# A change to a kernel

A Trainium2 kernel in raw Bass. Each change is traced through the code before it is run; then its result is given, and at the end why.

## The inputs

From the reference program:

~~~python
D_MODEL = 1024
BATCH = 1
SEQ = 512
DEPTH = 2
N_MIXERS = 3
GRID_W = 64
EPS = 1e-6
N_HEADS = 16
HEAD_DIM = D_MODEL // N_HEADS
N_KV_HEADS = 4
Q_BLOCK = 128
ROPE_THETA = 10000.0
HY_ORDER = 2
HY_EMB_DIM = 33
HY_FILTER_WIDTH = 64
HY_FAST_DECAY = 0.3
HY_SLOW_DECAY = 1.5
HY_TARGET = 1e-2
S5_GROUP = 16
S5_GROUPS = D_MODEL // S5_GROUP
S5_STATE = 64
S5_DT_MIN = 1e-3
S5_DT_MAX = 1e-1
D_FF = 2816
DEPTH_2 = 1
HEAD_DIM_2 = 64
N_HEADS_SWA = D_MODEL // (2 * HEAD_DIM_2)
N_KV_SWA = max(1, N_HEADS_SWA // 4)
N_HEADS_FOX = D_MODEL // (2 * HEAD_DIM_2)
WINDOW = 128
BLOCK = 128
D_FF_2 = ((8 * D_MODEL // 3 + 127) // 128) * 128
CONV_WIDTH = 3
NEG = -1e30
Q_A = N_HEADS_SWA * HEAD_DIM_2
KV_A = N_KV_SWA * HEAD_DIM_2
Q_B = N_HEADS_FOX * HEAD_DIM_2
F_B = N_HEADS_FOX
D_IN = Q_A + 2 * KV_A + 3 * Q_B + F_B
D_MIX = Q_A + Q_B
_drawn_inputs = setup_inputs
def setup_inputs(seed=0):
    out = dict(first_inputs(seed))
    for name, value in second_inputs(seed + 1).items():
        if name != "x":
            out[name + "_2"] = value
    return out
def setup_inputs(seed=0):
    import zlib
    import numpy as np
    out = dict(_drawn_inputs(seed))
    spreads = {}
    factors = {'norm1_g': 4.119,
     'norm2_g': 6.176,
     'final_g': 2.676,
     'attn_q_gain': 8.0,
     'attn_k_gain': 8.0,
     'hy_conv_b': 4.703,
     'hy_f_b1': 4.968,
     'hy_f_b2': 3.024,
     'hy_f_freq': 8.0,
     'ffn_conv_b': 8.0,
     'g_attn_2': 6.253,
     'sinks_2': 198.89,
     'g_mlp_2': 3.548,
     'conv_b_2': 8.0}
    for name, (base, spread) in spreads.items():
        noise = np.random.default_rng([zlib.crc32(name.encode()), seed]).standard_normal(out[name].shape)
        drawn = base * np.exp(spread * noise) if base else spread * noise
        out[name] = __import__('jax').numpy.asarray(drawn.astype(out[name].dtype))
    for name, factor in factors.items():
        out[name] = (out[name] * factor).astype(out[name].dtype)
    return out
~~~

## The kernel

This version passes the check below. Parts that the changes do not touch are left out, as marked.

~~~python
import math
import concourse.bass as bass
import numpy as np
from concourse import mybir
from concourse.alu_op_type import AluOpType as ALU
F32 = mybir.dt.float32
F32R = mybir.dt.float32r
ACT = mybir.ActivationFunctionType
AX = mybir.AxisListType
P = 128
L = 512
D = 1024
KT = D // P
LT = L // P
# ... lines 15 to 28 left out
ORDERS = 2
EMB = 33
FW = 64
# ... lines 32 to 51 left out
VECTOR_ROWS = _at
PT_TILES = -(-VECTOR_ROWS // P)
# ... lines 54 to 77 left out
    both = np.concatenate([per_channel, per_channel], axis=0)
# ... lines 79 to 98 left out
def build_program(nc, A, C, out):
    CONST0 = 16512
    X0 = CONST0 + 8192
    HH0 = X0 + KT * L * 4
    HL0 = HH0 + KT * L * 4
    UNIT = 2 * KT * P
    RAW0 = HL0 + KT * L * 4
    HI0 = RAW0 + 2 * UNIT * 4
    LO0 = HI0 + 2 * UNIT * 4
    AREA = LO0 + 2 * UNIT * 4
# ... lines 109 to 111 left out
    def at(name, offset, shape, dt=F32):
        return nc.alloc_sbuf_tensor_at(name, shape, dt, offset=offset)
    def sizeof(shape):
        return 4 * int(np.prod(shape[1:]))
    def region(start, *wanted):
        made = []
        for name, shape, dt in wanted:
            made.append(at(name, start, shape, dt))
            start += (sizeof(shape) + 31) // 32 * 32
            assert start <= TOP, name
        return made
    (ident, ones, eps_col, vec, mod, gsc, silu_c, head_mean, swap_m, gain_cols, fcols, rms_cols, rstd_cols,
     mxs, nmx, sums, recs, es, bf_col, sink_b, nrm_cols) = region(
        CONST0,
        ("ident", [P, P], F32), ("ones_col", [P, 2], F32), ("eps_col", [P, 1], F32),
        ("vec", [P, VECTOR_ROWS], F32), ("mod", [P, 3, 6 * KT], F32), ("gsc", [P, 3, 2, KT], F32),
        ("silu_c", [P, 2, KT], F32), ("head_mean", [P, 2], F32), ("swap_m", [P, P], F32),
        ("gain_cols", [P, 2], F32), ("fcols", [FW, 3], F32), ("rms_cols", [P, 2, 8], F32),
# ... lines 130 to 132 left out
    x = at("x_res", X0, [P, KT, L])
    hh = at("h_hi", HH0, [P, KT, L], F32R)
    hl = at("h_lo", HL0, [P, KT, L], F32R)
    raw = [at(f"w_raw{i}", RAW0 + i * UNIT * 4, [P, UNIT]) for i in range(2)]
    whi = [at(f"w_hi{i}", HI0 + i * UNIT * 4, [P, UNIT], F32R) for i in range(2)]
    wlo = [at(f"w_lo{i}", LO0 + i * UNIT * 4, [P, UNIT], F32R) for i in range(2)]
    ada_raw = [at(f"ada_raw{i}", ADA0 + i * TRIPLE * 4, [P, TRIPLE]) for i in range(2)]
# ... lines 140 to 154 stand in the diff
        ("dif_h", [P, LT, 512], F32R), ("dif_l", [P, LT, 512], F32R))
    assert AREA + 65536 <= ADA0
    arg, turns = region(AREA + 32768, ("sin_arg", [FW, L], F32), ("sin_turns", [FW, L], F32))
    x_rows = at("x_rows", HH0, [P, LT, D])
    NORM0 = AREA + 57344
    nsq, nt1, nacc = region(NORM0, ("norm_sq", [P, 2, 512], F32), ("norm_t", [P, 2, 512], F32),
                            ("norm_sum", [P, 512], F32))
    assert NORM0 + 10240 <= ADA0
    qh, kh, vh, rope, qsq, qf, qt = region(
        AREA, ("q_heads", [HD, HEADS, L], F32), ("k_heads", [HD, KV_HEADS, L], F32),
        ("v_rows", [P, LT, KV_HEADS * HD], F32), ("rope_sb", [P, 2, L], F32),
        ("q_sq", [P, 2, 512], F32), ("q_f", [P, 2, 512], F32), ("q_t", [P, 2, 512], F32))
    rx, = region(AREA + 61440, ("head_factors", [P, 2, 512], F32))
    assert AREA + 65536 <= ADA0
    probs1, = region(AREA + 45056, ("probs1", [P, 2, 512], F32))
    probsT1, = region(AREA + 49152, ("probsT1", [P, 2, LT, 512], F32))
    hid_h, hid_l, fc, fs, fh = region(
        AREA, ("hid_h", [P, FH, L], F32R), ("hid_l", [P, FH, L], F32R), ("conv_g", [P, 2, L], F32),
# ... lines 173 to 198 left out
    raw_done, hi_done, used = sem("raw_done"), sem("hi_done"), sem("units_used")
    ada_in = [sem("ada_in0"), sem("ada_in1")]
    ada_st, ada_mm, ada_ev = sem("ada_steps"), sem("ada_columns"), sem("ada_mods")
    prep = sems("prep", "small vecs consts x trans cols silu")
    sn = sems("sin", "pe chain act")
    fl = sems("filt", "in fb fbused fa as_ pm nmm nrec nbt nrow phi plo mhi mlo sp ev st")
    xs = sems("xload", "in pe ev")
    def load(sp, r, it, parts):
        if r >= 2:
            sp.wait_ge(raw_done, r - 1 + 2 * it)
        for dst, src in parts(raw[r % 2]):
            sp.dma_start(dst, src).then_inc(raw_in[r % 2], 16)
    def split_hi(act, r, s, it, n):
        act.wait_ge(raw_in[r % 2], 32 * (r // 2 + 1) + 32 * it)
        if s >= 2:
            act.wait_ge(used, s - 1 + 2 * it)
        nc.scalar.activation(whi[s % 2][:, :n], raw[r % 2][:, :n], ACT.Copy).then_inc(hi_done, 1)
    def split_lo(dve, r, s, it, n):
        dve.wait_ge(hi_done, s + 1 + 2 * it)
        nc.vector.tensor_tensor(wlo[s % 2][:, :n], raw[r % 2][:, :n], whi[s % 2][:, :n].bitcast(F32),
                                ALU.subtract).then_inc(raw_done, 1)
    def three_pass(out_ap, lhs, rhs, first, last, check=True):
# ... lines 221 to 234 left out
    def split_ahead(eng, split, n_units, r0, s0, n_el, nxt, body, take=2):
# ... lines 236 to 243 left out
    ring = {}
# ... lines 245 to 252 left out
        ring[name] = (r_at, s_at, n_el, units)
# ... lines 254 to 256 left out
        src = w.rearrange("(k p) n -> p k n", p=P)
# ... lines 258 to 266 left out
        src = w[half * FH * P:(half + 1) * FH * P, :].rearrange("(k p) n -> p k n", p=P)
# ... lines 268 to 305 left out
    def ada_step(dve, T, c, it):
        dve.wait_ge(ada_in[c % 2], 16 * (4 * T + c // 2 + 1) + 16 * it)
        dve.wait_ge(ada_st, 9 * T + 1 + c + 2 * it)
        which = T // 4
        s = silu_c[:, which, c:c + 1] if isinstance(it, int) else silu_c[:, which, bass.ds(c + 2 * it, 1)]
        nc.vector.scalar_tensor_tensor(ada_acc[:], ada_raw[c % 2][:], s, ada_acc[:], ALU.mult, ALU.add)\
          .then_inc(ada_st, 1)
    def ada_columns(pe, T):
        pe.wait_ge(ada_st, 9 * T + 9)
        for i in range(3 * KT):
            last = nc.tensor.matmul(bank[6][:, i:i + 1], ada_acc[:, i * P:(i + 1) * P], ones[:, 0:1], start=True, stop=True)
        last.then_inc(ada_mm, 1)
    def ada_mods(dve, T):
# ... lines 319 to 324 left out
        nc.vector.tensor_tensor(m, bank[6][:, 0:3 * KT], vec[:, bias:bias + 3 * KT], ALU.add).then_inc(ada_ev, 1)
        dve.wait_ge(ada_ev, 2 * T + 1)
        nc.vector.scalar_tensor_tensor(gsc[:, b, h, :], m[:, KT:2 * KT], 1.0, vec[:, gain:gain + KT],
                                       ALU.add, ALU.mult).then_inc(ada_ev, 1)
    vec_pieces = []
    for name, n in VECTORS:
# ... lines 331 to 335 left out
        while done < n:
            g = COL[name] + done
            take = min(n - done, P - g % P)
            vec_pieces.append((vec_raw[g % P:g % P + take, g // P, :], rows[done:done + take, :]))
# ... lines 340 to 343 left out
    SMALL = [(ident[:], C["identity"]), (head_mean[:], C["head_mean"]), (swap_m[:], C["swap"]),
# ... lines 345 to 348 left out
    FIRST = [(zt[:], C["pos_t"]), (fw1[:], A["hy_f_w1"][0]), (fw2[:], A["hy_f_w2"][0]),
             (fcols[:, 0:1], column("hy_f_b1")), (fcols[:, 1:2], column("hy_f_b2")), (fcols[:, 2:3], column("hy_f_freq"))]
    FILT = [(fw3[:], A["hy_f_w3"][0]), (decay[:], C["decay"].rearrange("(t p) d -> p t d", p=P))]
    def table_parts(table, part):
        src = C[table][part].rearrange("(t p) k -> p t k", p=P)
        def parts(slot):
            v = slot[:].rearrange("p (t k) -> p t k", t=LT)
# ... lines 356 to 375 stand in the diff
    def prep_pe(pe):
        pe.wait_ge(prep["vecs"], 16 * len(vec_pieces))
        pe.wait_ge(prep["consts"], 16 * len(SMALL))
        for t in range(PT_TILES):
            n = min(P, VECTOR_ROWS - t * P)
            last = nc.tensor.transpose(bank[6 + t // 4][:, (t % 4) * P:(t % 4) * P + n], vec_raw[0:n, t, :], ident[0:n, 0:n])
        last.then_inc(prep["trans"], 1)
    def silu_act(act):
        act.wait_ge(prep["cols"], 2)
        nc.scalar.activation(silu_c[:].rearrange("p a k -> p (a k)"), vec[:, COL["c"]:COL["c"] + 2 * KT], ACT.Silu)\
          .then_inc(prep["silu"], 1)
    def sin_pe(pe):
        pe.wait_ge(prep["small"], 16 * len(FIRST))
        nc.tensor.matmul(bank[0][0:FW, :], fw1[:], zt[:], start=True, stop=True).then_inc(sn["pe"], 1)
        pe.wait_ge(sn["act"], 1)
        nc.tensor.matmul(bank[1][0:FW, :], fw2[:], a1[:], start=True, stop=True).then_inc(sn["pe"], 1)
    def sin_dve(dve):
        n = 0
        for i in range(2):
            dve.wait_ge(sn["pe"], i + 1)
            for step in range(6):
                if n:
                    dve.wait_ge(sn["chain"], n)
                if step == 0:
                    if i:
                        dve.wait_ge(sn["act"], i)
                    ins = nc.vector.tensor_scalar(arg[:], bank[i][0:FW, :], fcols[:, i:i + 1], fcols[:, 2:3], ALU.add, ALU.mult)
# ... lines 403 to 414 left out
    def sin_act(act):
        for i, dst in enumerate((a1, a2)):
            act.wait_ge(sn["chain"], 6 * (i + 1))
            nc.scalar.activation(dst[:], arg[:], ACT.Sin).then_inc(sn["act"], 1)
    fl_st = [sem("filt_stored0"), sem("filt_stored1")]
    GROUPS = 2 * ORDERS
    tab_done = sem("tk_tables")
    def tables_act(act, name, hi):
        r0 = ring[name][0]
        for part in range(2):
            act.wait_ge(raw_in[(r0 + part) % 2], 32 * ((r0 + part) // 2 + 1))
            nc.scalar.activation(hi[:, part], raw[(r0 + part) % 2][:].rearrange("p (t k) -> p t k", t=LT), ACT.Copy)\
              .then_inc(tab_done, 1)
    def tables_dve(dve, name, hi, lo, before):
        r0 = ring[name][0]
        for part in range(2):
            dve.wait_ge(tab_done, before + part + 1)
            nc.vector.tensor_tensor(lo[:, part], raw[(r0 + part) % 2][:].rearrange("p (t k) -> p t k", t=LT),
                                    hi[:, part].bitcast(F32), ALU.subtract).then_inc(raw_done, 1)
    def filt_mm(pe, n):
# ... lines 435 to 441 left out
        ins.then_inc(fl["fb"], 1)
    def norm_mm(pe, n):
        pe.wait_ge(fl["fa"], n + 1)
        if n >= LT and n % LT == 0:
            pe.wait_ge(fl["nrec"], 2 * (n // LT))
        for b in range(4):
            ins = nc.tensor.matmul(bank[7][:, b:b + 1], asum[:, n % 2, b * P:(b + 1) * P], ones[:, 0:1],
                                   start=(n % LT == 0 and b == 0), stop=(n % LT == LT - 1), skip_group_check=True)
        ins.then_inc(fl["nmm"], 1)
    def norm_row_mm(pe, g):
# ... lines 452 to 454 left out
        for b in range(4):
            ins = nc.tensor.transpose(bank[6][:, b * P:(b + 1) * P], nrm_cols[:, b:b + 1].broadcast_to([P, P]), ident[:])
        ins.then_inc(fl["nbt"], 1)
    def spectra_mm(pe, g, part, k):
        e = 8 * g + 4 * part + k
        if e >= 2:
            pe.wait_ge(fl["ev"], e - 1)
        src = ((sum_h, sum_l), (dif_h, dif_l))[part]
        for t in range(LT):
            if k == 0:
                pe.wait_ge(fl["mlo" if part else "plo"], LT * g + t + 1)
            ks = slice(k * P, (k + 1) * P)
            ins = three_pass(bank[4 + e % 2][:], (tk_h[:, part, t, ks], tk_l[:, part, t, ks]),
                             (src[0][:, t], src[1][:, t]), t == 0, t == LT - 1)
        ins.then_inc(fl["sp"], 1)
    def filter_pe(pe):
        pe.wait_ge(sn["act"], 2)
# ... lines 472 to 487 stand in the diff
        chain = [0]
        step = sem("filt_zero_row")
        def fb(n):
            g, t = divmod(n, LT)
            dve.wait_ge(fl["fb"], n + 1)
            if n >= 2:
                dve.wait_ge(fl["pm"], n - 1)
                dve.wait_ge(fl["as_"], n - 1)
            dec = decay[:, t, (g % 2) * 512:(g % 2) * 512 + 512]
            nc.vector.tensor_tensor(fwd[:, n % 2], bank[2 * (n % 2)][:], dec, ALU.mult)
            ins = nc.vector.tensor_tensor(bwd[:, n % 2], bank[2 * (n % 2) + 1][:], dec, ALU.mult)
            if t == 0:
                ins.then_inc(step, 1)
                chain[0] += 1
                dve.wait_ge(step, chain[0])
                ins = nc.vector.memset(bwd[0:1, n % 2, :], 0.0)
            ins.then_inc(fl["fbused"], 1)
        def asum_(n):
            dve.wait_ge(fl["as_"], n + 1)
            if n >= 2:
                dve.wait_ge(fl["nmm"], n - 1)
            nc.vector.tensor_tensor(asum[:, n % 2], afwd[:], abwd[:], ALU.add).then_inc(fl["fa"], 1)
        def lo(n, part):
            dve.wait_ge(fl["mhi" if part else "phi"], n + 1)
            src, h, l_ = ((sum_f, sum_h, sum_l), (dif_f, dif_h, dif_l))[part]
            nc.vector.tensor_tensor(l_[:, n % LT], src[:, n % LT], h[:, n % LT].bitcast(F32), ALU.subtract)\
              .then_inc(fl["mlo" if part else "plo"], 1)
# ... lines 515 to 519 left out
        def ev(g, part, k):
            e = 8 * g + 4 * part + k
            dve.wait_ge(fl["sp"], e + 1)
            dve.wait_ge(fl["nrow"], g + 1)
            if e >= 2:
                dve.wait_ge(fl_st[e % 2], 16 * (e // 2))
            nc.vector.tensor_tensor(spec_out[:, e % 2], bank[4 + e % 2][:], rn_row[:], ALU.mult).then_inc(fl["ev"], 1)
        dve.wait_ge(fl["in"], 32)
        for n in range(LT):
# ... lines 529 to 538 stand in the diff
            m = LT * (g + 1)
            more = g + 1 < GROUPS
# ... lines 541 to 572 stand in the diff
            if n:
                act.wait_ge(fl["fa"], n)
            nc.scalar.activation(afwd[:], fwd[:, n % 2], ACT.Abs)
            nc.scalar.activation(abwd[:], bwd[:, n % 2], ACT.Abs).then_inc(fl["as_"], 1)
        def hi(n, part):
            act.wait_ge(fl["pm"], n + 1)
            if n >= LT:
# ... lines 580 to 589 stand in the diff
            act.wait_ge(fl["nbt"], g + 1)
            if g:
                act.wait_ge(fl["ev"], 8 * g)
            nc.scalar.activation(rn_row[:], bank[6][:], ACT.Copy).then_inc(fl["nrow"], 1)
            if g + 1 < GROUPS:
                for t in range(LT):
# ... lines 596 to 598 left out
    def filter_pool(pool):
        for n in range(GROUPS * LT):
# ... lines 601 to 605 left out
            nc.gpsimd.tensor_tensor(sum_f[:, t], fwd[:, n % 2], bwd[:, n % 2], ALU.add)
            nc.gpsimd.tensor_tensor(dif_f[:, t], fwd[:, n % 2], bwd[:, n % 2], ALU.subtract).then_inc(fl["pm"], 1)
# ... lines 608 to 610 left out
    def filter_sp(sp):
        for e in range(8 * GROUPS):
            g, part, k = e // 8, e // 4 % 2, e % 4
            o, dh = divmod(g, 2)
            sp.wait_ge(fl["ev"], e + 1)
            sp.dma_start(spectra[o, 2 * dh:2 * dh + 2, :, k, part, :].rearrange("q p c -> p q c"),
                         spec_out[:, e % 2].rearrange("p (q c) -> p q c", q=2)).then_inc(fl_st[e % 2], 16)
    def xload_sp(sp):
        sp.wait_ge(fl["fbused"], GROUPS * LT)
        sp.dma_start(x_rows[:], A["x"][0].rearrange("(t p) d -> p t d", p=P)).then_inc(xs["in"], 16)
    def xload_pe(pe):
        pe.wait_ge(xs["in"], 16)
        for k in range(KT):
            if k >= 4:
                pe.wait_ge(xs["ev"], k - 3)
# ... lines 626 to 637 stand in the diff
    class Norm:
        def __init__(self, ready, scale, shift, mods, nxt=None):
            self.s = norm_sems
            self.late = (ring[nxt][0] + 1, ring[nxt][1] + 1, ring[nxt][2]) if nxt else None
            self.ready, self.scale, self.shift, self.mods = ready, scale, shift, mods
            self.a, self.b, self.m = KT * norm_count["norms"], norm_count["norms"], KT * norm_count["modulated"]
# ... lines 644 to 656 stand in the diff
              .then_inc(s["rt"], 1)
            if self.late:
                r, su, n_el = self.late
                split_hi(act, r, su, 0, n_el)
            if self.shift is not None:
# ... lines 662 to 676 stand in the diff
                nc.gpsimd.tensor_tensor(wlo[su % 2][:, :n_el], raw[r % 2][:, :n_el], whi[su % 2][:, :n_el].bitcast(F32),
                                        ALU.subtract).then_inc(raw_done, 1)
        def pe(self, pe):
            s = self.s
            pe.wait_ge(s["ac"], ADDS * (self.b + 1))
            for t, src in enumerate((nacc, nsq[:, 0], nsq[:, 1])):
                if t:
                    pe.wait_ge(s["sq"], self.a + KT - 2 + t)
                for b in range(LT):
                    ins = nc.tensor.matmul(bank[7][:, b:b + 1], src[:, b * P:(b + 1) * P], ones[:, 0:1],
                                           start=(t == 0 and b == 0), stop=(t == 2), skip_group_check=True)
            ins.then_inc(s["st"], 1)
            pe.wait_ge(s["rc"], self.b + 1)
            for b in range(LT):
                ins = nc.tensor.transpose(bank[6][:, b * P:(b + 1) * P], rstd_cols[:, 0, b:b + 1].broadcast_to([P, P]), ident[:])
            ins.then_inc(s["bc"], 1)
        def dve(self, dve):
# ... lines 694 to 699 left out
            dve.wait_ge(self.ready[0], self.ready[1] + KT)
            for t in range(KT + 1):
# ... lines 702 to 711 left out
                if t >= 1:
                    dve.wait_ge(s["hi"], self.m + t)
                    nc.vector.scalar_tensor_tensor(hl[:, t - 1], nt1[:, (t - 1) % 2], self.shift(t - 1),
                                                   hh[:, t - 1].bitcast(F32), ALU.add, ALU.subtract).then_inc(s["lo"], 1)
            if self.late:
                dve.wait_ge(raw_done, self.late[0] + 1)
    def mod_norm(ready, b, h, nxt=None):
        return Norm(ready, lambda t: gsc[:, b, h, t:t + 1],
                    lambda t: mod[:, b, h * 3 * KT + t:h * 3 * KT + t + 1], 2 * (2 * b + h) + 2, nxt)
# ... lines 721 to 725 left out
    rp_in, qk = sem("rope_in"), sems("qk", "h0 qf st sw t rt rc rx bc done vd rot")
    NQK = 2 * 5
    qkv_r, qkv_s = ring["qkv"][0], ring["qkv"][1]
# ... lines 729 to 739 left out
    def project_pair(pe, s, dsts, ready):
        w = slot_w(s)
        for k in range(KT):
            pe.wait_ge(ready[0], ready[1] + k + 1)
# ... lines 744 to 757 left out
    def qkv_pe(pe, norm):
        def stat(T):
# ... lines 760 to 765 left out
            ins.then_inc(qk["st"], 1)
# ... lines 767 to 775 left out
rx[:, T % 2, b * P:(b + 1) * P], ident[:])
            ins.then_inc(qk["bc"], 1)
        for i in range(6):
            pe.wait_ge(raw_done, qkv_r + i + 1)
            if i < 5:
                for h in range(2):
# ... lines 782 to 788 left out
                    elif T > 1:
                        project(qkv_s + i, h, bank[T % 4][:]).then_inc(used if h else qk["h0"], 1)
# ... lines 791 to 812 left out
    def qkv_act(act, splits):
        def tile_in(T):
            if T % 2:
                act.wait_ge(used, qkv_s + T // 2 + 1)
            else:
                act.wait_ge(qk["h0"], T // 2 + 1)
            if T >= 2:
                act.wait_ge(qk["st"], T - 1)
# ... lines 821 to 824 left out
        def root(T):
            act.wait_ge(qk["st"], T + 1)
# ... lines 827 to 836 left out
        act.wait_ge(used, qkv_s + 6)
# ... lines 838 to 840 left out
    def qkv_dve(dve, splits):
# ... lines 842 to 848 left out
        def rotate(T):
# ... lines 850 to 855 left out
            nc.vector.tensor_tensor(qt[:, T % 2], qt[:, T % 2], qf[:, T % 2], ALU.add).then_inc(qk["rot"], 1)
# ... lines 857 to 877 left out
    class Attend:
# ... lines 879 to 885 left out
        def last(self, t):
# ... lines 887 to 933 left out
        def act(self, act, extra=None):
            s, steps = self.s, self.steps
            def move(i):
                h, t = steps[i]
                act.wait_ge(s["tr"], self.i0 + i + 1)
                if h >= 2:
                    act.wait_ge(s["o"], self.h0 + h - 1)
                n = self.width(t) // P
                nc.scalar.activation(self.probsT[:, h % 2, 0:n, t * P:(t + 1) * P],
                                     bank[3 + i % 2][:, 0:n * P].rearrange("p (k q) -> p k q", k=n), ACT.Copy).then_inc(s["pt"], 1)
            def heads_out(j):
                act.wait_ge(s["o"], self.h0 + 2 * j + 2)
                nc.scalar.activation(hh[:, self.tile0 + j], bank[5][:], ACT.Copy).then_inc(s["oh"], 1)
            for i, (h, t) in enumerate(steps):
                act.wait_ge(s["nm"], self.i0 + i + 1)
                if i >= 2:
                    act.wait_ge(s["tr"], self.i0 + i - 1)
                w = self.width(t)
                if self.kind == "alibi":
                    nc.scalar.activation(es[:, i % 4:i % 4 + 1], sink_b[:, h:h + 1], ACT.Exp, bias=nmx[:, i % 4:i % 4 + 1])
                    src, sc = biased[:, i % 2, 0:w], 1.0
                else:
                    src, sc = bank[i % 3][:, 0:w], SCALE
                nc.scalar.activation(self.probs[:, i % 2, 0:w], src, ACT.Exp, bias=nmx[:, i % 4:i % 4 + 1], scale=sc,
                                     accum_out=sums[:, i % 4:i % 4 + 1]).then_inc(s["ex"], 1)
                if i >= 1:
                    move(i - 1)
                if i % LT == 2 and i // LT >= 2 and i // LT % 2 == 0:
                    heads_out(i // LT // 2 - 1)
            move(len(steps) - 1)
            heads_out(self.heads // 2 - 1)
# ... lines 965 to 1022 left out
    class Back:
# ... lines 1024 to 1030 left out
        def pe(self, pe):
            for i in range(4):
                pe.wait_ge(raw_done, self.r0 + i + 1)
# ... lines 1034 to 1045 left out
        def dve(self, dve, split):
            for i in range(4):
                for h in range(2):
# ... lines 1049 to 1053 left out
                    nc.vector.scalar_tensor_tensor(x[:, m], bank[m % 4][:], gate(self.b, 0, m, 0, 0), x[:, m],
                                                   ALU.mult, ALU.add).then_inc(self.s["x"], 1)
        def act(self, act, split):
            for i in range(4):
                split(i)
    class Ffn:
        def __init__(self, b, w_up, w_down, norm, conv_w, conv_b, gate_off, both, nxt, T):
            self.s = sems(f"ffn{b}", "t0 a1 cv cg sl hd hi hl dn xd")
# ... lines 1062 to 1076 left out
        def pe(self, pe):
            s = self.s
            for half in (0, 1):
                r0, s0 = self.up[half][0:2]
                def up(c, it, half=half, r0=r0, s0=s0, gated=False):
                    U = FH * half + c
                    pe.wait_ge(raw_done, r0 + c + 1 + 2 * it)
# ... lines 1084 to 1104 left out
                def down(c, it, half=half, r0=r0, s0=s0):
                    V = KT * half + c
                    pe.wait_ge(raw_done, r0 + c + 1 + 2 * it)
# ... lines 1108 to 1119 left out
        def act(self, act):
            s = self.s
            for half in (0, 1):
                r0, s0, n_el, n = self.up[half]
                def up(c, it, half=half, s0=s0):
                    U = FH * half + c
                    p = U % 2
                    act.wait_ge(s["t0"], U + 1 + 2 * it)
                    g = self.cols(half, c, it, "g")
                    mid = g[2] if self.both else g[1]
                    nc.scalar.activation(fc[:, p], bank[2 * p][:], ACT.Identity, bias=g[3], scale=mid).then_inc(s["a1"], 1)
                    act.wait_ge(used, s0 + c + 1 + 2 * it)
                    if self.both:
                        v = self.cols(half, c, it, "v")
                        nc.scalar.activation(fv[:, p], bank[2 * p + 1][:], ACT.Identity, bias=v[3], scale=v[2]).then_inc(s["a1"], 1)
                    act.wait_ge(s["cg"], U + 1 + 2 * it)
                    nc.scalar.activation(fs[:, p], fc[:, p], ACT.Silu).then_inc(s["sl"], 1)
                    act.wait_ge(s["hd"], U + 1 + 2 * it)
                    nc.scalar.activation(tile_of(hid_h, c, it, 2), fh[:, p], ACT.Copy).then_inc(s["hi"], 1)
                act.preload_act_table(ACT.Silu)
                split_ahead(act, split_hi, n, r0, s0, n_el, self.dn[half][0:3], up)
                nxt = self.up[1][0:3] if half == 0 else self.nxt
                r0, s0, n_el, n = self.dn[half]
                split_ahead(act, split_hi, n, r0, s0, n_el, nxt, lambda c, it: None, 2 - half)
        def cols(self, half, c, it, which):
# ... lines 1145 to 1149 left out
        def dve(self, dve):
            s = self.s
            for half in (0, 1):
                r0, s0, n_el, n = self.up[half]
                def up(c, it, half=half):
# ... lines 1155 to 1157 left out
                    if not self.both:
                        dve.wait_ge(s["a1"], U + 1 + 2 * it)
                        nc.vector.scalar_tensor_tensor(fc[:, p, 1:L], bank[2 * p][:, 0:L - 1], g[0], fc[:, p, 1:L],
                                                       ALU.mult, ALU.add).then_inc(s["cv"], 1)
                        dve.wait_ge(s["cv"], U + 1 + 2 * it)
                        nc.vector.scalar_tensor_tensor(fc[:, p, 0:L - 1], bank[2 * p][:, 1:L], g[2], fc[:, p, 0:L - 1],
                                                       ALU.mult, ALU.add).then_inc(s["cg"], 1)
                        val = bank[2 * p + 1][:]
                    else:
                        v = self.cols(half, c, it, "v")
                        dve.wait_ge(s["a1"], 2 * U + 1 + 4 * it)
                        nc.vector.scalar_tensor_tensor(fc[:, p, 1:L], bank[2 * p][:, 0:L - 1], g[1], fc[:, p, 1:L],
                                                       ALU.mult, ALU.add).then_inc(s["cv"], 1)
                        dve.wait_ge(s["cv"], 3 * U + 1 + 6 * it)
                        nc.vector.scalar_tensor_tensor(fc[:, p, 2:L], bank[2 * p][:, 0:L - 2], g[0], fc[:, p, 2:L],
                                                       ALU.mult, ALU.add).then_inc(s["cg"], 1)
                        dve.wait_ge(s["a1"], 2 * U + 2 + 4 * it)
                        nc.vector.scalar_tensor_tensor(fv[:, p, 1:L], bank[2 * p + 1][:, 0:L - 1], v[1], fv[:, p, 1:L],
                                                       ALU.mult, ALU.add).then_inc(s["cv"], 1)
                        dve.wait_ge(s["cv"], 3 * U + 2 + 6 * it)
                        nc.vector.scalar_tensor_tensor(fv[:, p, 2:L], bank[2 * p + 1][:, 0:L - 2], v[0], fv[:, p, 2:L],
                                                       ALU.mult, ALU.add).then_inc(s["cv"], 1)
# ... lines 1180 to 1187 left out
                nxt = self.up[1][0:3] if half == 0 else self.nxt
# ... lines 1189 to 1193 left out
                def down(c, it, half=half, s0=s0):
# ... lines 1195 to 1197 left out
                    nc.vector.scalar_tensor_tensor(xt, bank[4 + V % 2][:], gate(self.b, 1, c, it, 2), xt,
                                                   ALU.mult, ALU.add).then_inc(s["xd"], 1)
# ... lines 1200 to 1207 left out
    def hyena_sp(sp):
        over(sp, IN_UNITS, lambda c, it: load(sp, in_r + c, it, cols2(A["hy_w_in"][0], 2 * P * c, 4 * P, it)))
        for part in range(2):
            load(sp, ring["td"][0] + part, 0, table_parts("dft_signal", part))
        for i in range(2):
            sp.wait_ge(fl_st[i], 16 * 4 * GROUPS)
# ... lines 1214 to 1216 left out
    def hyena_in_pe(pe, norm):
        def unit(c, it, gated=False):
            pe.wait_ge(raw_done, in_r + c + 1 + 2 * it)
# ... lines 1220 to 1246 left out
    def hyena_in_dve(dve):
        def unit(c, it):
            for h in range(2):
                dve.wait_ge(hs["m"], 2 * c + h + 1 + 4 * it)
                t1 = u_tile(c, it, h, slice(1, L))
                nc.vector.scalar_tensor_tensor(t1, bank[2 * (c % 2) + h][:, 0:L - 1], dcol("hy_conv_w", 2 * c + h, it, 4), t1,
                                               ALU.mult, ALU.add).then_inc(hs["d1"], 1)
            for h in range(2):
                dve.wait_ge(hs["d1"], 2 * c + h + 1 + 4 * it)
                t0 = u_tile(c, it, h, slice(0, L - 1))
                nc.vector.scalar_tensor_tensor(t0, bank[2 * (c % 2) + h][:, 1:L], dcol("hy_conv_w", 6 * KT + 2 * c + h, it, 4), t0,
                                               ALU.mult, ALU.add).then_inc(hs["d2"], 1)
# ... lines 1259 to 1306 left out
    def hyena_pe(pe):
        for n in range(KT):
            turn_pe(pe, n)
        pe.wait_ge(raw_done, ring["td"][0] + 2)
# ... lines 1311 to 1318 left out
    def hyena_dve(dve):
# ... lines 1320 to 1326 left out
        def product(g):
# ... lines 1328 to 1330 left out
            for k in range(LT):
# ... lines 1332 to 1344 left out
                if k == LT - 1:
                    ins.then_inc(raw_done, 1)
                nc.vector.tensor_tensor(y_f[:, 1], pt1[:, 1], pt2[:, 0], ALU.add).then_inc(hs["yf"], 1)
# ... lines 1348 to 1398 left out
    hy = sems("hybrid", "in hp ea ed ft fc fb ch fa aux wfh stored ones")
# ... lines 1400 to 1402 left out
    def hybrid_sp(sp):
# ... lines 1404 to 1411 left out
        sp.wait_ge(hy["fb"], 1)
        for i, src in enumerate((f_8, f_m8)):
# ... lines 1414 to 1416 left out
        for i, dst in enumerate((qfx[HD:HD + 1], kfx[HD + 1:HD + 2])):
            sp.dma_start(dst, gates[i].unsqueeze(0)).then_inc(hy["aux"], 16)
    def hybrid_pool(pool):
        pool.wait_ge(n6.done[0], n6.done[1] + KT)
        pool.wait_ge(raw_done, win_r + 2)
# ... lines 1422 to 1439 left out
    def hybrid_pe(pe, norm):
        for i in range(9):
            pe.wait_ge(raw_done, win_r + i + 1)
# ... lines 1443 to 1482 left out
    def tile_ready(eng, T):
        if T % 2:
            eng.wait_ge(used, win_s + T // 2 + 1)
        else:
            eng.wait_ge(hy["hp"], T // 2 + 1)
# ... lines 1488 to 1508 left out
    def hybrid_dve(dve, splits):
# ... lines 1510 to 1516 left out
        for T in range(18):
# ... lines 1518 to 1531 left out
            if T == 10:
# ... lines 1533 to 1539 left out
                nc.vector.tensor_scalar(f_m8[:], f_n[:], -1.0 / SCALE, None, ALU.mult).then_inc(hy["fb"], 1)
    fo = sems("out", "pe ev")
    fo_dma = sem("out_stored")
    def out_pe(pe, norm):
        pe.wait_ge(norm.done[0], norm.done[1] + KT)
        for i in range(2 * LT):
            t, half = divmod(i, 2)
            if i >= 4:
                pe.wait_ge(fo["ev"], i - 3)
            for k in range(4):
                ins = nc.tensor.transpose(bank[i % 4][:, k * P:(k + 1) * P], x[:, 4 * half + k, t * P:(t + 1) * P], ident[:])
            ins.then_inc(fo["pe"], 1)
    def out_act(act):
        for i in range(2 * LT):
            t, half = divmod(i, 2)
            act.wait_ge(fo["pe"], i + 1)
            nc.scalar.activation(out_rows[:, t, half * 512:half * 512 + 512], bank[i % 4][:], ACT.Copy).then_inc(fo["ev"], 1)
    def out_sp(sp):
        for t in range(LT):
            sp.wait_ge(fo["ev"], 2 * t + 2)
            sp.dma_start(out[0, t * P:(t + 1) * P, :], out_rows[:, t]).then_inc(fo_dma, 16)
        sp.wait_ge(fo_dma, 16 * LT)
    back1 = Back("wo", "wo", A["attn_w_o"][0], 0, (hh, hl), lambda k: [(attn1.s["ol"], attn1.j0 + k + 1)])
# ... lines 1563 to 1569 stand in the diff
    n4 = mod_norm((back2.s["x"], 0), 1, 1, "up1_0")
    ffn1 = Ffn(1, A["ffn_w_up"][1], A["ffn_w_down"][1], n4, "ffn_conv_w", "ffn_conv_b", 0, False, ring["win"][0:3], 4)
    n5 = Norm((ffn1.s["xd"], KT), lambda t: col("final_g", t), None, None)
    n6 = mod_norm(n5.done, 2, 0, "win")
    n7 = mod_norm((back3.s["x"], 0), 2, 1, "up2_0")
    ffn2 = Ffn(2, A["w_up_2"], A["w_down_2"], n7, "conv_w_2", "conv_b_2", FF, True, None, None)
    n8 = Norm((ffn2.s["xd"], KT), lambda t: col("g_final_2", t), None, None)
    def ahead(split, eng, key, nxt):
        r0, s0, n_el, n = ring[key]
        def go(i):
            if i + 2 < n:
                split(eng, r0 + i + 2, s0 + i + 2, 0, n_el)
            elif nxt and not (i + 1 == n and nxt.startswith("up")):
                r, s, m, _ = ring[nxt]
                split(eng, r + i + 2 - n, s + i + 2 - n, 0, m)
        return go
    with nc.Block() as block:
        @block.sync
        def _(sp):
            prep_sp(sp)
            for i in range(2):
                load(sp, qkv_r + i, 0, cols2(A["attn_w_qkv"][0], 2 * P * i, 0, 0))
            filter_sp(sp)
            xload_sp(sp)
            sp.wait_ge(fl["ev"], 8 * GROUPS)
            sp.dma_start(rope[:], C["rope"].rearrange("s p l -> p s l")).then_inc(rp_in, 16)
            for i in range(2, 6):
                load(sp, qkv_r + i, 0, cols2(A["attn_w_qkv"][0], 2 * P * i, 0, 0))
# ... lines 1598 to 1602 left out
            hybrid_sp(sp)
            back3.sp(sp)
            ffn2.sp(sp)
            out_sp(sp)
        @block.gpsimd
        def _(pool):
# ... lines 1609 to 1615 stand in the diff
            for T in (2, 3):
                ada_load_first(pool, T)
                ada_load_rest(pool, T)
            n3.pool(pool)
            n4.pool(pool)
            pool.wait_ge(used, out_s + 4)
            for T in (4, 5):
                ada_load_first(pool, T)
                ada_load_rest(pool, T)
            n5.pool(pool)
            n6.pool(pool)
            hybrid_pool(pool)
            n7.pool(pool)
            n8.pool(pool)
# ... lines 1630 to 1645 stand in the diff
            n2.act(act)
            ffn0.act(act)
            n3.act(act)
            hyena_in_act(act)
            hyena_act(act)
            back2.act(act, ahead(split_hi, act, "hyout", "up1_0"))
# ... lines 1652 to 1655 left out
            hybrid_act(act, ahead(split_hi, act, "win", "wout"))
            swa.act(act)
            fox.act(act)
            back3.act(act, ahead(split_hi, act, "wout", "up2_0"))
            n7.act(act)
            ffn2.act(act)
            n8.act(act)
# ... lines 1663 to 1675 stand in the diff
            attn1.dve(dve, lambda i: ada_step(dve, 1, i // 8, 0) if i % 8 == 5 else None)
            ada_mods(dve, 1)
            back1.dve(dve, ahead(split_lo, dve, "wo", "up0_0"))
            n2.dve(dve)
            ffn0.dve(dve)
            n3.dve(dve)
            ada_step(dve, 3, KT - 1, 0)
            hyena_in_dve(dve)
            hyena_dve(dve)
            back2.dve(dve, ahead(split_lo, dve, "hyout", "up1_0"))
# ... lines 1686 to 1689 left out
            ada_step(dve, 5, KT - 1, 0)
            hybrid_dve(dve, ahead(split_lo, dve, "win", "wout"))
            swa.dve(dve)
            fox.dve(dve)
            back3.dve(dve, ahead(split_lo, dve, "wout", "up2_0"))
            n7.dve(dve)
            ffn2.dve(dve)
# ... lines 1697 to 1704 stand in the diff
            xload_pe(pe)
            n1.pe(pe)
            qkv_pe(pe, n1)
            attn1.pe(pe, [(qk["done"], NQK), (qk["vd"], 1)])
            ada_columns(pe, 1)
            back1.pe(pe)
# ... lines 1711 to 1734 left out
def kernel(**inputs):
# ... lines 1736 to 1739 left out
    for name in USED_INPUTS:
        a = np.ascontiguousarray(inputs[name])
        arrays[f"in_{name}"] = a
        A[name] = nc.dram_tensor(f"in_{name}", a.shape, mybir.dt.from_np(a.dtype), kind="ExternalInput").ap()
    for name, a in shape_constants().items():
        a = np.ascontiguousarray(a)
        arrays[f"table_{name}"] = a
        C[name] = nc.dram_tensor(f"table_{name}", a.shape, mybir.dt.from_np(a.dtype), kind="ExternalInput").ap()
# ... lines 1748 to 1751 left out
~~~

## The check

Each version is built for the chip and then run in the instruction-level simulator with its race detector on. The run must end, and the outputs must be finite and agree with the reference within bounds. A version can fail by a data race, a semaphore race, a deadlock, NaN or inf, wrong values, a read of memory that it has not written, or a refusal by the build. The simulator fills memory that was never written with NaN and refuses most reads of bytes that still belong to an earlier tile. The race detector takes semaphore waits and drains, with what follows from them, as order. Queue order serves between TensorE's matmuls and transposes, except in the row-tile case below; on another engine it does not order a compute instruction's write after an earlier compute instruction's read, whatever the distance. It also counts as data races, when nothing orders them, two engines on one PSUM bank and 32-partition quadrant, reads included; two matmuls from different row tiles of one tiling mode into one bank and quadrant; and two Pool instructions in which different Q7 cores both read or both write the same 16 partitions, the cores being counted from each operand's start partition. A wait on an engine's compute instruction covers its earlier compute instructions. Most reads of SBUF or PSUM bytes last written under another tensor's name are refused, padding included.

## Change 1, to the kernel above

~~~diff
--- before.py
+++ after.py
@@ -140,15 +140,16 @@
     ada_acc = at("ada_acc", ADA0 + 2 * TRIPLE * 4, [P, TRIPLE])
     bank = [nc.alloc_psum_tensor(f"bank{i}", [P, 512], F32) for i in range(8)]
     spectra = nc.dram_tensor("spectra", (ORDERS, NCH, P, LT, 2, CH), F32).ap()
-    vec_raw = at("vec_raw", X0, [P, PT_TILES, P])
     sum_f, dif_f = region(X0, ("sum_f", [P, LT, 512], F32), ("dif_f", [P, LT, 512], F32))
     decay = at("decay_sb", HH0, [P, LT, D])
     fw3 = at("fw3", HL0, [FW, 4 * D])
-    fwd, bwd, afwd, abwd, asum, spec_out, rn_row, zt, a1, a2, fw1, fw2 = region(
+    fwd, bwd, afwd, abwd, asum, spec_out, rn_row, zt, a1, a2, fw1, fw2, vec_raw = region(
         HI0, ("fwd", [P, 2, 512], F32), ("bwd", [P, 2, 512], F32), ("afwd", [P, 512], F32),
         ("abwd", [P, 512], F32), ("asum", [P, 2, 512], F32), ("spec_out", [P, 2, 512], F32),
         ("rn_row", [P, 512], F32), ("pos_sb", [EMB, L], F32), ("a1", [FW, L], F32),
-        ("a2", [FW, L], F32), ("fw1", [EMB, FW], F32), ("fw2", [FW, FW], F32))
+        ("a2", [FW, L], F32), ("fw1", [EMB, FW], F32), ("fw2", [FW, FW], F32),
+        ("vec_raw", [P, PT_TILES, P], F32))
+    assert HI0 + 29184 + sizeof([P, PT_TILES, P]) <= AREA
     tk_h, tk_l, sum_h, sum_l, dif_h, dif_l = region(
         AREA, ("tk_h", [P, 2, LT, 512], F32R), ("tk_l", [P, 2, LT, 512], F32R),
         ("sum_h", [P, LT, 512], F32R), ("sum_l", [P, LT, 512], F32R),
@@ -356,20 +357,21 @@
             return [(v[:, t:t + 2, :], src[:, t:t + 2, :]) for t in (0, 2)]
         return parts
     def prep_sp(sp):
+        for dst, src in FILT:
+            sp.dma_start(dst, src).then_inc(fl["in"], 16)
+        for part in range(2):
+            load(sp, ring["tk"][0] + part, 0, table_parts("dft_kernel", part))
         for dst, src in vec_pieces:
             sp.dma_start(dst, src).then_inc(prep["vecs"], 16)
-        for part in range(2):
-            load(sp, ring["tk"][0] + part, 0, table_parts("dft_kernel", part))
-        for dst, src in FILT:
-            sp.dma_start(dst, src).then_inc(fl["in"], 16)
     def prep_act(act):
         for dst, src in FIRST:
             act.dma_start(dst, src).then_inc(prep["small"], 16)
         for dst, src in SMALL:
             act.dma_start(dst, src).then_inc(prep["consts"], 16)
-    def prep_dve(dve):
+    def ones_dve(dve):
         nc.vector.memset(ones[:], 1.0)
         nc.vector.memset(eps_col[:], EPS).then_inc(prep["cols"], 1)
+    def prep_dve(dve):
         dve.wait_ge(prep["trans"], 1)
         nc.vector.tensor_copy(vec[:, 0:4 * P], bank[6][:, 0:4 * P])
         nc.vector.tensor_copy(vec[:, 4 * P:VECTOR_ROWS], bank[7][:, 0:VECTOR_ROWS - 4 * P]).then_inc(prep["cols"], 1)
@@ -472,16 +474,18 @@
         pe.wait_ge(fl["in"], 32)
         for n in range(LT):
             filt_mm(pe, n)
-        pe.wait_ge(raw_done, 2)
         for g in range(GROUPS):
             for t in range(LT):
                 norm_mm(pe, LT * g + t)
+            if g == 0:
+                prep_pe(pe)
+                pe.wait_ge(raw_done, 2)
             for part in range(2):
                 for k in range(LT):
                     spectra_mm(pe, g, part, k)
                     if part == 0 and k == 0:
                         norm_row_mm(pe, g)
-                    nxt = {(0, 1): 0, (0, 2): 1, (1, 0): 2, (1, 1): 3}.get((part, k))
+                    nxt = {(0, 0): 0, (0, 1): 1, (0, 3): 2, (1, 0): 3}.get((part, k))
                     if nxt is not None and g + 1 < GROUPS:
                         filt_mm(pe, LT * (g + 1) + nxt)
     def filter_dve(dve):
@@ -529,10 +533,12 @@
             fb(n)
             if n:
                 asum_(n - 1)
+        tables_dve(dve, "tk", tk_h, tk_l, 0)
         asum_(LT - 1)
         for n in range(LT):
             lo(n, 0)
         rec(0)
+        prep_dve(dve)
         dve.wait_ge(prep["silu"], 1)
         ada_zero(dve, 0)
         for g in range(GROUPS):
@@ -541,32 +547,32 @@
             for t in range(LT):
                 lo(LT * g + t, 1)
             ev(g, 0, 0)
-            ev(g, 0, 1)
             if more:
                 fb(m)
-            ev(g, 0, 2)
+            ev(g, 0, 1)
             if more:
                 fb(m + 1)
                 asum_(m)
+            ev(g, 0, 2)
+            ada_step(dve, 0, 2 * g, 0)
             ev(g, 0, 3)
             if more:
                 asum_(m + 1)
-            ada_step(dve, 0, 2 * g, 0)
+                fb(m + 2)
             ev(g, 1, 0)
-            if more:
-                fb(m + 2)
-            ev(g, 1, 1)
             if more:
                 fb(m + 3)
                 asum_(m + 2)
+            ev(g, 1, 1)
+            if more:
                 asum_(m + 3)
                 for t in range(LT):
                     lo(m + t, 0)
-            ada_step(dve, 0, 2 * g + 1, 0)
             ev(g, 1, 2)
-            ev(g, 1, 3)
             if more:
                 rec(g + 1)
+            ada_step(dve, 0, 2 * g + 1, 0)
+            ev(g, 1, 3)
     def filter_act(act):
         def abs_(n):
             act.wait_ge(fl["fbused"], n + 1)
@@ -580,10 +586,12 @@
                 act.wait_ge(fl["sp"], 8 * (n // LT - 1) + 4 * (part + 1))
             src, h = ((sum_f, sum_h), (dif_f, dif_h))[part]
             nc.scalar.activation(h[:, n % LT], src[:, n % LT], ACT.Copy).then_inc(fl["mhi" if part else "phi"], 1)
+        tables_act(act, "tk", tk_h)
         for n in range(LT):
             abs_(n)
         for n in range(LT):
             hi(n, 0)
+        silu_act(act)
         for g in range(GROUPS):
             for t in range(LT):
                 hi(LT * g + t, 1)
@@ -626,12 +634,17 @@
             for t in range(LT):
                 ins = nc.tensor.transpose(bank[k % 4][:, t * P:(t + 1) * P], x_rows[:, t, k * P:(k + 1) * P], ident[:])
             ins.then_inc(xs["pe"], 1)
-    def xload_act(act):
+    def xload_act(act, norm):
         act.wait_ge(fl["plo"], GROUPS * LT)
         act.wait_ge(fl["mlo"], GROUPS * LT)
         for k in range(KT):
             act.wait_ge(xs["pe"], k + 1)
             nc.scalar.activation(x[:, k], bank[k % 4][:], ACT.Copy).then_inc(xs["ev"], 1)
+            norm.square(act, k)
+            if k == 3:
+                for i in range(2):
+                    act.wait_ge(fl_st[i], 16 * 4 * GROUPS)
+                split_hi(act, qkv_r, qkv_s, 0, UNIT)
     norm_sems = sems("norm", "sq ac st rt rc bc t1 hi lo")
     ADDS = KT - 3
     norm_count = {"norms": 0, "modulated": 0}
@@ -644,13 +657,17 @@
             norm_count["norms"] += 1
             norm_count["modulated"] += shift is not None
             self.done = (norm_sems["lo"], self.a)
+        def square(self, act, t):
+            act.wait_ge(self.ready[0], self.ready[1] + t + 1)
+            if t >= 2:
+                act.wait_ge(self.s["ac"], ADDS * self.b + max(t - 2, 1))
+            nc.scalar.activation(nsq[:, t % 2], x[:, t], ACT.Square).then_inc(self.s["sq"], 1)
         def act(self, act):
+            for t in range(KT):
+                self.square(act, t)
+            self.factors_act(act)
+        def factors_act(self, act):
             s = self.s
-            for t in range(KT):
-                act.wait_ge(self.ready[0], self.ready[1] + t + 1)
-                if t >= 2:
-                    act.wait_ge(s["ac"], ADDS * self.b + max(t - 2, 1))
-                nc.scalar.activation(nsq[:, t % 2], x[:, t], ACT.Square).then_inc(s["sq"], 1)
             act.preload_act_table(ACT.Sqrt)
             act.wait_ge(s["st"], self.b + 1)
             nc.scalar.activation(rms_cols[:, 0, 0:LT], bank[7][:, 0:LT], ACT.Sqrt, bias=eps_col[:], scale=1.0 / D)\
@@ -662,15 +679,19 @@
                 for t in range(KT):
                     act.wait_ge(s["t1"], self.m + t + 1)
                     nc.scalar.activation(hh[:, t], nt1[:, t % 2], ACT.Identity, bias=self.shift(t)).then_inc(s["hi"], 1)
-        def pool(self, pool):
+        def add_squares(self, eng, ops):
             s = self.s
             if self.b:
-                pool.wait_ge(s["st"], self.b)
+                eng.wait_ge(s["st"], self.b)
             for t in range(1, KT - 2):
-                pool.wait_ge(s["sq"], self.a + t + 1)
+                eng.wait_ge(s["sq"], self.a + t + 1)
                 if t >= 2:
-                    pool.wait_ge(s["ac"], ADDS * self.b + t - 1)
-                nc.gpsimd.tensor_tensor(nacc[:], nsq[:, 0] if t == 1 else nacc[:], nsq[:, t % 2], ALU.add).then_inc(s["ac"], 1)
+                    eng.wait_ge(s["ac"], ADDS * self.b + t - 1)
+                ops.tensor_tensor(nacc[:], nsq[:, 0] if t == 1 else nacc[:], nsq[:, t % 2], ALU.add).then_inc(s["ac"], 1)
+        def pool(self, pool):
+            self.add_squares(pool, nc.gpsimd)
+            self.split_late(pool)
+        def split_late(self, pool):
             if self.late:
                 r, su, n_el = self.late
                 pool.wait_ge(hi_done, su + 1)
@@ -1563,7 +1584,7 @@
     back2 = Back("hyout", "hyout", A["hy_w_out"][0], 1, (z_h, z_l), lambda k: [(hs["zl2"], k + 1)])
     back3 = Back("wout", "wout", A["w_out_2"], 2, (hh, hl),
                  lambda k: [(swa.s["ol"], swa.j0 + k + 1)] if k < 4 else [(fox.s["ol"], fox.j0 + k - 3)])
-    n1 = mod_norm((xs["ev"], 0), 0, 0)
+    n1 = mod_norm((xs["ev"], 0), 0, 0, "qkv")
     n2 = mod_norm((back1.s["x"], 0), 0, 1, "up0_0")
     ffn0 = Ffn(0, A["ffn_w_up"][0], A["ffn_w_down"][0], n2, "ffn_conv_w", "ffn_conv_b", 0, False, ring["hyin"][0:3], 2)
     n3 = mod_norm((ffn0.s["xd"], KT), 1, 0, "hyin")
@@ -1609,7 +1630,7 @@
             ada_load_first(pool, 0)
             filter_pool(pool)
             ada_load_first(pool, 1)
-            n1.pool(pool)
+            n1.split_late(pool)
             qkv_pool(pool)
             ada_load_rest(pool, 1)
             n2.pool(pool)
@@ -1630,16 +1651,10 @@
         @block.scalar
         def _(act):
             prep_act(act)
-            silu_act(act)
             sin_act(act)
-            tables_act(act, "tk", tk_h)
             filter_act(act)
-            for i in range(2):
-                act.wait_ge(fl_st[i], 16 * 4 * GROUPS)
-            split_hi(act, qkv_r, qkv_s, 0, UNIT)
-            split_hi(act, qkv_r + 1, qkv_s + 1, 0, UNIT)
-            xload_act(act)
-            n1.act(act)
+            xload_act(act, n1)
+            n1.factors_act(act)
             qkv_act(act, ahead(split_hi, act, "qkv", "wo"))
             attn1.act(act)
             back1.act(act, ahead(split_hi, act, "wo", "up0_0"))
@@ -1663,13 +1678,12 @@
             out_act(act)
         @block.vector
         def _(dve):
-            prep_dve(dve)
+            ones_dve(dve)
             sin_dve(dve)
-            tables_dve(dve, "tk", tk_h, tk_l, 0)
             filter_dve(dve)
             ada_mods(dve, 0)
+            n1.add_squares(dve, nc.vector)
             split_lo(dve, qkv_r, qkv_s, 0, UNIT)
-            split_lo(dve, qkv_r + 1, qkv_s + 1, 0, UNIT)
             n1.dve(dve)
             qkv_dve(dve, ahead(split_lo, dve, "qkv", "wo"))
             ada_zero(dve, 1)
@@ -1697,8 +1711,6 @@
             n8.dve(dve)
         @block.tensor
         def _(pe):
-            prep_pe(pe)
-            pe.wait_ge(prep["cols"], 2)
             sin_pe(pe)
             filter_pe(pe)
             ada_columns(pe, 0)
~~~

### Trace

1. The hunks in order.
- Allocation: `vec_raw` moves from X0 to the end of the HI0 region, with a new assert.
- `prep_sp`: FILT, then tables, then `vec_pieces`. `prep_dve` is split into `ones_dve` and the copies of banks 6 and 7.
- `filter_pe`: `prep_pe(pe)` and the `raw_done` 2 wait now follow group 0's `norm_mm` calls; the `nxt` map changes.
- `filter_dve`: `tables_dve` goes before `asum_(LT - 1)`, `prep_dve` goes after `rec(0)`; ev, fb, asum_, rec and ada_step change order.
- `filter_act`: tables first, `silu_act` after the first hi calls.
- `xload_act`: squares and `split_hi` of unit 0 join the loop.
- `Norm` is cut into `square`, `factors_act`, `add_squares` and `split_late`; n1 gets nxt "qkv" and its sum moves to VectorE.
- Block bodies: the calls move to match.

2. Space for `vec_raw`. The tensors before it take 4096 + 4096 + 2048 + 2048 + 4096 + 4096 + 2048 + 2048 + 2048 + 2048 + 256 + 256 = 29184 bytes, which is the assert's constant. HI0 to AREA is 4 * 2048 * 4 = 32768, which leaves 3584, or seven tiles of 512 bytes. `VECTOR_ROWS` is set in lines left out. `prep_dve` copies `VECTOR_ROWS - 4 * P` columns from bank 7, so there are five to eight tiles; only eight would trip the assert. The printed lines show no refusal.

3. Does the old space still suit the other users? `sum_f` and `dif_f` at X0 no longer share bytes with `vec_raw`, so the late transposes do not read bytes that Pool has rewritten. The late `wlo[1]` covers HI0+24576 to 32768 and so includes `vec_raw`, but it is written long after group 0, behind `hi_done` and the x load chain. That move is sound.

4. Start-up waits. `sin_pe` waits `prep["small"]` 16 * len(FIRST) before using fw1 and zt. `sin_dve` reads `fcols` after `sn["pe"]`, which follows from that same wait. `ones` is written by VectorE before `sin_dve`; `norm_mm` reads it after `fl["fa"]`, an increment on VectorE that comes later. `ident` is first read in `prep_pe`, after `prep["consts"]`. Each of these has its order.

5. PE in group 0, with LT = 4. `norm_mm(0)` to `norm_mm(3)` write `bank[7][:, b:b + 1]` for b = 0..3: columns 0 to 3 hold the sums of absolute values. `norm_mm(3)` waits `fl["fa"]` 4 and increments `nmm` to 4. Then `prep_pe` runs. It waits only `prep["vecs"]` and `prep["consts"]`, both DMA counts. Its transposes go to `bank[6 + t // 4][:, (t % 4) * P:...]`: t = 0..3 fill bank 6, and t = 4 writes `bank[7][:, 0:n]`, covering columns 0 to 3.

6. Who reads those sums, and when? The body of `rec` is left out. The printed `norm_mm` waits `fl["nrec"]`, `2 * (n // LT)`, before the first write of the next group's sums to bank 7, so that count protects their reader. `nrm_cols`, which `norm_row_mm` broadcasts, must come from these columns. On VectorE the order is `asum_(3)`, four `lo(n, 0)`, `rec(0)`, `prep_dve`. `asum_(3)` releases `norm_mm(3)`, while `rec(0)` comes later, after four waits on `phi`. Does PE wait for `nrec` 2 before t = 4 of `prep_pe`? Nothing between `norm_mm(pe, LT * g + t)` and `prep_pe(pe)` waits for it. The matmul side writes bank 7 while VectorE's read of it is still open. The two are unordered, and if the transposes land first, the norms are taken from vector rows.

7. Could the DMA waits order it by accident? `vec_pieces` are issued by SP and the consts by ACT, with no wait on `nrec` in `prep_sp` or `prep_act`. They can be complete well before group 0 ends. No order follows.

8. Bank 6 as well. After `prep_pe`, PE waits `raw_done` 2, then `spectra_mm(pe, 0, 0, 0)` waits `plo` 1 to 4; the `lo` calls that supply them precede `rec(0)`. `norm_row_mm(pe, 0)` then writes `bank[6]` from `nrm_cols`. VectorE reads bank 6 in `prep_dve`, after `rec(0)`. A wait on `rec(0)`'s result would not cover the later `tensor_copy(vec[:, 0:4 * P], bank[6]...)`. The old `pe.wait_ge(prep["cols"], 2)`, which held PE until the copies were done, is removed and does not reappear in the diff. The three opening lines of `norm_row_mm` are left out, so this second conflict leans on unseen waits, but the diff does not touch them, and before the change they had no need of one on `cols`.

9. Does anything hang before that? ACT runs the tables, four abs, four hi, then `silu_act`, which waits `cols` 2. VectorE gives it in `prep_dve`, needing `trans`, which needs `norm_mm(3)`, then `fa` 4 and `as_` 4, all earlier on ACT. `tables_dve` needs `tab_done`, which ACT gives first. No cycle appears.

10. The later ring order for g = 0: PE's `filt_mm` 4 to 7 stand after (0,0), (0,1), (0,3) and (1,0), and VectorE's fb(4) to fb(7) follow ev at the same places. `asum_(4)` comes after `prep_dve` on VectorE, so `norm_mm(4)`, which waits `fa` 5, cannot overwrite bank 7 under the vector copy.

11. n1. `square(act, k)` writes `nsq` at AREA+57344, which was `dif_l`; its last readers are PE's spectra matmuls, and ACT has waited `xs["pe"]`, later on PE. `add_squares` on VectorE waits `sq` and `ac`, and its operands lie in SBUF, which is legal. ACT splits unit 0 at k == 3 and unit 1 in `factors_act`; Pool's `split_late` waits `hi_done` su + 1. The `raw_done` order is kept by the final wait in `Norm.dve`. These close.

12. Weighing. The PSUM page of the Trainium skill counts a TensorE write beside a VectorE access to one bank and quadrant as a collision, and no wait separates `prep_pe`'s bank 7 transposes from `rec(0)`. The bank 6 pair is a second instance. Overwritten sums would also give wrong values, but the unordered accesses are met first. The forecast is a data race on bank 7 in group 0.

Verdict before the run: it fails with a data race (chance of passing: 5 in 100).

### Result

The version failed with a data race.

~~~text
PsumBankConflict: PSUM bank conflict (core 0): DVE READ(bank7) and the earlier PE WRITE(bank7) both use PSUM bank 7, partitions 0-31, and nothing orders them: the earlier instruction is PE instruction #31 and engine DVE is only synchronized with PE instructions through #26.
Prior Instruction I-8357 :  PE Matmult out=[dt.float32@bank7_set:[[512, 128], [1, 128]]] in=[dt.float32@ident_49_set:[[128, 128], [1, 128]], dt.float32@vec_raw_98_set+512:[[768, 128], [1, 128]]] start_tensor_calc=True stop_tensor_calc=True is_transpose=True tile_size=(128, 128) tile_position=(0, 0) 
Current Instruction I-4060 : DVE Reciprocal wait:S[filt_nmm]>=4 out=[dt.float32@nrm_cols_69_set:[[4, 128], [1, 4]]] in=[dt.float32@bank7_set:[[512, 128], [1, 4]]]  update:S[filt_nrec]++1
~~~

## Trying a fix

Step 6 found it: `rec(0)`'s Reciprocal, waiting `filt_nmm` 4, reads bank 7 beside PE #31 of `prep_pe`; DVE is synchronized only through #26. PE needs `nrec` 2 before those transposes and, for step 8's bank 6 pair, `cols` 2 after them.

~~~diff
--- before.py
+++ after.py
@@ -479,5 +479,7 @@
                 norm_mm(pe, LT * g + t)
             if g == 0:
+                pe.wait_ge(fl["nrec"], 2)
                 prep_pe(pe)
+                pe.wait_ge(prep["cols"], 2)
                 pe.wait_ge(raw_done, 2)
             for part in range(2):
@@ -563,7 +565,7 @@
             if more:
                 fb(m + 3)
-                asum_(m + 2)
             ev(g, 1, 1)
             if more:
+                asum_(m + 2)
                 asum_(m + 3)
                 for t in range(LT):
@@ -695,4 +697,5 @@
             if self.late:
                 r, su, n_el = self.late
+                pool.wait_ge(raw_done, r)
                 pool.wait_ge(hi_done, su + 1)
                 nc.gpsimd.tensor_tensor(wlo[su % 2][:, :n_el], raw[r % 2][:, :n_el], whi[su % 2][:, :n_el].bitcast(F32),
~~~

Both waits close the bank pairs without a cycle. Two hidden faults are mended too. `asum_(6)` needs `nmm` 5, behind spectra 7, which needs `ev` 6 from the later `ev(0, 1, 1)`: a deadlock, so the sum moves after it. Pool's unit 1 could raise `raw_done` before VectorE's unit 0; waiting `raw_done` r orders them. Left-out waits remain the main risk, but the printed chains favour passing. Chance of passing: 82 in 100.

The patched version passed the check.

The run confirms that the patched version has no race on bank 7; it was not run on a chip. The patch cures the fault and gives up PE's freedom to start group 0's spectra before the copies end, and `asum_(m + 2)`'s earlier place. The `cols`, `asum_` and `raw_done` edits were not tested alone. The try left unsaid that the bank 6 pair leans on `norm_row_mm`'s left-out opening.

## Why change 1 failed

The deciding rule is on the PSUM page of the Trainium skill: a TensorE write and a VectorE access to one bank and quadrant at once collide. Before the change `prep_pe` ran first, and `pe.wait_ge(prep["cols"], 2)` held PE until VectorE had copied banks 6 and 7 out.

On a chip, overlap raises the collision error, and transposes that land before the Reciprocal replace the sums, though how often is not run.

The trace in hindsight. Steps 5 and 6 decided it; step 6 inferred the reader from left-out `rec`, and the Reciprocal confirms it. The pitch 768 gives six tiles, settling step 2: 29184 + 3072 = 32256, under 32768.

Step 9 places `fa` 4 on ACT, but `asum_` on VectorE gives it. That start-up order has no cycle, but step 10, which walks the later order, misses one. `asum_(6)` waits `nmm` 5 from `norm_mm(4)`, which follows spectra 7 on PE. Spectra 7 waits `ev` 6, given by `ev(0, 1, 1)`, and the change put that after `asum_(6)`. No run reached this deadlock; the patched version moves the sum back.

Step 11 is false: "The `raw_done` order is kept by the final wait in `Norm.dve`". That wait follows both increments. ACT splits unit 1 without waiting for VectorE's unit 0, so Pool's increment could come first and meet SP's wait in `load` for `r - 1`, that is `qkv_r + 1`, before it loads unit 2. That is a semaphore race that no run showed; the patched version makes Pool wait `raw_done` r, which counts unit 0.

Step 8's bank 6 fault was not reported. In the patched version PE waits `cols` 2 before its next write to that bank.

To carry over. When a start-up step that uses PSUM is moved into a later phase, list what that phase holds in the same banks and find, for each reader, the wait that stops PE from writing there, including waits deleted with the old position.
